# A change to a kernel

A Trainium2 kernel in raw Bass. Each change is traced through the code before it is run; then its result is given, and at the end why.

## The inputs

From the reference program:

~~~python
D_MODEL = 1024
BATCH = 1
SEQ = 2048
DEPTH = 1
GRID_W = 64
NA_W = D_MODEL // 2
NA_HEAD_DIM = 64
NA_HEADS = NA_W // NA_HEAD_DIM
NA_KH = 8
NA_KW = 16
ML_W = D_MODEL // 2
ML_HEADS = 4
ML_HEAD_DIM = ML_W // ML_HEADS
MIX_W = NA_W + ML_W
ML_CHUNK = 64
CONV_W = 5
EPS = 1e-6
IN_SPLITS = (NA_W,) * 4 + (ML_W,) * 5 + (ML_HEADS,) * 4
IN_W = 4 * NA_W + 5 * ML_W + 4 * ML_HEADS
HEAD_DIM = 64
MIX_WIDTH = D_MODEL
FOURIER_WIDTH = MIX_WIDTH // 2
ATTN_WIDTH = MIX_WIDTH - FOURIER_WIDTH
N_FOURIER_GROUPS = FOURIER_WIDTH // HEAD_DIM
N_SLOTS = ATTN_WIDTH // HEAD_DIM
DILATED_CONFIGS = ((128, 1), (512, 4), (2048, 16))
N_CFG = len(DILATED_CONFIGS)
N_ATTN_HEADS = N_SLOTS * N_CFG
QKV_WIDTH = N_ATTN_HEADS * HEAD_DIM
IN_WIDTH = 2 * FOURIER_WIDTH + 3 * QKV_WIDTH + ATTN_WIDTH
SPLIT_POINTS = tuple(int(p) for p in np.cumsum([FOURIER_WIDTH, FOURIER_WIDTH, QKV_WIDTH, QKV_WIDTH, QKV_WIDTH]))
NORM_EPS = 1e-6
MASK_VALUE = -1e30
_drawn_inputs = setup_inputs
def setup_inputs(seed=0):
    out = dict(first_inputs(seed))
    for name, value in second_inputs(seed + 1).items():
        if name != "x":
            out[name + "_2"] = value
    return out
def setup_inputs(seed=0):
    import zlib
    import numpy as np
    out = dict(_drawn_inputs(seed))
    spreads = {}
    factors = {'b_ada': 3.652,
     'norm_w': 2.731,
     'conv_b': 8.0,
     'rpb': 8.0,
     'ml_norm_w': 3.635,
     'norm_w_2': 6.355,
     'q_norm_w_2': 8.0,
     'k_norm_w_2': 8.0}
    for name, (base, spread) in spreads.items():
        noise = np.random.default_rng([zlib.crc32(name.encode()), seed]).standard_normal(out[name].shape)
        drawn = base * np.exp(spread * noise) if base else spread * noise
        out[name] = __import__('jax').numpy.asarray(drawn.astype(out[name].dtype))
    for name, factor in factors.items():
        out[name] = (out[name] * factor).astype(out[name].dtype)
    return out
~~~

## The kernel

This version passes the check below. Parts that the changes do not touch are left out, as marked.

~~~python
from contextlib import ExitStack
import numpy as np
import concourse.bass as bass
from concourse import mybir
F32 = mybir.dt.float32
ALU = mybir.AluOpType
ACT = mybir.ActivationFunctionType
P = 128
T = 2048
D = 1024
KC = D // P
TB = 512
NTB = T // TB
NT = T // P
HALF = D // 2
EPS = 1e-6
BIG = 1e30
GRID_W = 64
# ... lines 19 to 29 left out
NA_CG = GRID_W // NA_TC
# ... lines 31 to 34 left out
N_CFG = len(DILATIONS)
# ... lines 36 to 47 left out
def need(eng, sem, value):
    if value > 0:
        eng.wait_ge(sem, value)
# ... lines 51 to 58 left out
def modulate_and_norm(nc, t, hT, c_act, w_first, w_first_in):
    with ExitStack() as ctx:
        sems = []
        sb, ps, sem = open_memory(nc, ctx, sems)
        NB = 5
        h = KC // 2
        ada = sb("ada", [P, NB, h, TB])
        xg = sb("xg", [P, NTB, 4, D])
        ident = sb("ident0", [P, P])
        c_col = sb("c_col", [P, KC])
        b_col = sb("b_col", [P, 2 * KC])
        nw = sb("nw", [P, KC])
        one = sb("one0", [1, 1])
        mod = sb("mod", [P, 2 * KC])
        gain = sb("gain", [P, KC])
        epst = sb("eps0", [P, 1])
# ... lines 75 to 81 stand in the diff
        ps_x = ps("ps_x", [P, 4, TB])
        c_in = sem("m_c_in")
        ident_in = sem("m_ident_in")
        smalls = sem("m_smalls")
        ada_in = [sem(f"m_ada{i}") for i in range(NB)]
        x_in = [sem(f"m_x{i}") for i in range(NTB)]
# ... lines 88 to 94 left out
        summed = sem("m_summed")
        rooted = sem("m_rooted")
        recip = sem("m_recip")
        scaled = sem("m_scaled")
        turned = sem("m_turned")
        out_act = sem("m_out_act")
        out_dve = sem("m_out_dve")
# ... lines 102 to 107 stand in the diff
                def load(n):
                    j, i = divmod(n, 2)
                    need(sp, ada_used, n - NB + 1)
                    sp.dma_start(ada[:, n % NB], w_v[:, h * i:h * i + h, j * TB:(j + 1) * TB]).then_inc(ada_in[n % NB], 16)
                sp.dma_start(c_col[:], t["c"].rearrange("a (k p) -> p (a k)", p=P), allow_slow_non_contiguous=True).then_inc(c_in, 16)
                for n in range(6):
                    load(n)
                sp.dma_start(xg[:, 0], x_v[:, 0]).then_inc(x_in[0], 16)
                load(6)
                load(7)
# ... lines 118 to 146 stand in the diff
                    dve.wait_ge(rooted, g + 1)
                    nc.vector.reciprocal(rstd[:, 4 * g:4 * g + 4], root[:, 4 * g:4 * g + 4]).then_inc(recip, 1)
                    dve.wait_ge(recip, g + 1)
                    for j in range(4 * g, 4 * g + 4):
                        nc.vector.tensor_scalar(xg[:, g, j % 4], xg[:, g, j % 4], rstd[:, j:j + 1], None, ALU.mult).then_inc(scaled, 1)
                def row(j):
                    dve.wait_ge(ada_used, 2 * j + 2)
                    nc.vector.tensor_copy(mod_row[:, j * TB:(j + 1) * TB], ps_row[:, j % 2]).then_inc(row_out, 1)
                nc.vector.memset(epst[:], EPS).then_inc(eps_out, 1)
                nc.vector.memset(one[:], 1.0).then_inc(eps_out, 1)
                for j in range(N_ROWS - 1):
# ... lines 158 to 176 stand in the diff
                    pe.wait_ge(scaled, 4 * g + 4)
# ... lines 178 to 184 stand in the diff
                def modulation(j):
                    need(pe, row_out, j - 1)
                    for i in range(2):
                        n = 2 * j + i
                        pe.wait_ge(ada_in[n % NB], 16 * (n // NB + 1))
# ... lines 190 to 201 left out
                for g in range(NTB):
                    turn(g)
        clear(nc, sems, sems[0])
def mlstm(nc, t, hT, mix, c_act, w_first, w_first_in):
# ... lines 206 to 209 left out
    with ExitStack() as ctx:
# ... lines 211 to 213 left out
        K_, Q_, Z_, V_, O_ = range(NW)
# ... lines 215 to 221 left out
        og = sb("og", [P, NT, P])
# ... lines 223 to 248 left out
        raw = og[:, :, :].rearrange("p c l -> p (c l)")
# ... lines 250 to 259 left out
        gate_row = rb[0:1, :, :, :].rearrange("p a b l -> p (a b l)")[:, 0:D].rearrange("p (a n) -> p a n", n=TB)
# ... lines 261 to 291 left out
        out_act = sem("l_out_act")
        out_dve = sem("l_out_dve")
# ... lines 294 to 297 left out
        o_ready = sem("l_o_ready")
# ... lines 299 to 323 left out
        NB = 4 * NW
        NA = 4 * V_
# ... lines 326 to 331 left out
        def evicted(n):
            return (out_act, n + 1, NA) if n < NA else (out_dve, n - NA + 1, NB - NA)
        with nc.Block() as block:
            @block.sync
            def _(sp):
                def load(x, s):
                    if x > LAST:
                        return
                    if s == O_ and x == LAST:
                        sp.wait_ge(proj, NB * x + 4)
                    elif x > 0:
                        sp.wait_ge(proj, NB * (x - 1) + 4 * s + 4)
                    c0 = col[s] * HALF + heads[x] * P
                    sp.dma_start(weights(x, s), w_v[:, :, c0:c0 + P]).then_inc(w_in[s], 16)
                def fetch(x, b):
                    if x > LAST:
                        return
                    need(sp, decays, 4 * (NTB * x + b) - 4)
                    h = heads[x]
                    sp.dma_start(rb[:, b % 2], t["r_rows"][:, h, b * TB:(b + 1) * TB].partition_broadcast(P)).then_inc(rb_in[b % 2], 16)
                def fetch_bias(x):
                    if x > LAST:
                        return
                    need(sp, out_dve, (NB - NA) * x)
# ... lines 356 to 406 left out
                sp.dma_start(gate_row, t["b_ada"][0:1, 2 * D:3 * D].rearrange("a (m n) -> a m n", n=TB)).then_inc(gate_in, 16)
                sp.wait_ge(padded, 48)
                sp.wait_ge(gate_out, 2)
                sp.dma_start(t["gate_row"], rb[0:1, :, :, :].rearrange("p a b l -> p (a b l)")[:, 0:D]).then_inc(gate_stored, 16)
                sp.wait_ge(gate_stored, 16)
            @block.gpsimd
            def _(pool):
# ... lines 414 to 418 left out
                def combine(x, b):
                    n = NTB * x + b
                    pool.wait_ge(divided, n + 1)
                    pool.wait_ge(o_ready, x + 1)
                    nc.gpsimd.tensor_tensor(hn[:, b % 2, :, 0, 0:P], hn[:, b % 2, :, 0, 0:P], hn[:, b % 2, :, 1, 0:P], ALU.add).then_inc(both, 1)
                    pool.wait_ge(both, n + 1)
                    nc.gpsimd.tensor_tensor(og[:, 4 * b:4 * b + 4], og[:, 4 * b:4 * b + 4], hn[:, b % 2, :, 0, 0:P], ALU.mult).then_inc(gated, 1)
# ... lines 426 to 449 left out
            def _(pe):
                def project(x, m0, m1):
                    if x > LAST:
                        return
                    for m in range(m0, m1):
                        n, k = divmod(m, KC)
                        s = n // 4
                        if k == 0:
# ... lines 458 to 463 left out
                            if n >= 2:
                                done, value, each = evicted(n - 2)
                                pe.wait_ge(done, each * x + value)
                            elif x > 0:
                                done, value, each = evicted(NB + n - 2)
                                pe.wait_ge(done, each * (x - 1) + value)
# ... lines 470 to 474 left out
                def project_turned(x, n):
# ... lines 476 to 478 left out
                    done, value, each = evicted(n - 2)
                    pe.wait_ge(done, each * x + value)
                    w = weights(x, s)
                    for j in range(4):
                        c = 4 * (n % 4) + j
                        for k in range(KC):
                            last = nc.tensor.matmul(bank[n % 2][:, j * P:(j + 1) * P], hT[:, k, c * P:(c + 1) * P], w[:, k], start=(k == 0), stop=(k == KC - 1))
                    last.then_inc(proj, 1)
                def modulate(m0, m1):
                    for m in range(m0, m1):
                        n, k = divmod(m, KC)
                        if k == 0:
                            pe.wait_ge(ada_in[n], 16)
                            pe.wait_ge(out_dve, (NB - NA) * ML_HEADS)
# ... lines 493 to 495 left out
                def turn(x, i):
                    if i >= 2:
                        pe.wait_ge(k_weighed, 2 * (NS * x + i - 1))
                    elif x > 0:
                        pe.wait_ge(h_out, NTB * x)
# ... lines 501 to 503 left out
                def product(x, i):
                    pe.wait_ge(k_weighed, 2 * (NS * x + i + 1))
                    if i == 0:
                        pe.wait_ge(out_dve, (NB - NA) * x + 4)
# ... lines 508 to 527 left out
                def turn_out(x, b):
# ... lines 529 to 531 left out
                    else:
                        pe.wait_ge(h_out, NTB * x + b - 1)
                    for j in range(4):
                        last = nc.tensor.transpose(bank[2 + b % 2][:, j * P:(j + 1) * P], og[:, 4 * b + j], ident[:])
# ... lines 536 to 544 left out
                for tb in range(NTB):
                    for k in range(KC):
                        last = nc.tensor.matmul(bank[2 + tb][:], wg[:, k], hT[:, k, tb * TB:(tb + 1) * TB], start=(k == 0), stop=(k == KC - 1))
# ... lines 548 to 551 left out
                for n in range(GB):
                    if n >= 2:
                        pe.wait_ge(cols_out, n - 1)
                    for j in range(4):
                        dr, c = divmod(4 * n + j, NT)
# ... lines 557 to 564 left out
                for x in range(ML_HEADS):
                    for n in range(NA, NB):
# ... lines 567 to 592 left out
                    for b in range(NTB):
# ... lines 594 to 596 left out
            def _(act):
                def evict(x, n):
                    if x > LAST:
                        return
                    s, tb = divmod(n, 4)
# ... lines 602 to 604 left out
                    if s == Z_:
                        nc.scalar.activation(mix[:, h, b], bank[n % 2][:], ACT.Silu, bias=small[:, h, 4:5]).then_inc(out_act, 1)
                    else:
# ... lines 608 to 610 left out
                        nc.scalar.activation(pre[:, s, 2 + b.start:2 + b.stop], bank[n % 2][:], ACT.Identity, bias=small[:, h, bc:bc + 1]).then_inc(out_act, 1)
                def weigh(x, i):
# ... lines 613 to 615 left out
                    for dr, c in ((0, i), (1, NT - 1 - i)):
                        nc.scalar.activation(kw[:, i % 2, dr], bank[2 + i % 2][:, dr * P:(dr + 1) * P], ACT.Identity,
                                             scale=gates[:, c, dr, 3, h:h + 1]).then_inc(k_weighed, 1)
                def exps(x, c):
                    h = heads[x]
                    act.wait_ge(masked, 2 * (NTB * x + c // 4 + 1))
                    need(act, scored, NT * x + max(c - 1, 0))
                    for dr in range(2):
                        last = nc.scalar.activation(dm[:, c % 2, dr], rb[:, (c // 4) % 2, dr, (c % 4) * P:(c % 4 + 1) * P], ACT.Exp, bias=gates[:, c, dr, 0, h:h + 1])
                    last.then_inc(decays, 1)
                def scale_cross(x, c):
# ... lines 627 to 629 left out
                    for dr in range(2):
                        nc.scalar.activation(hbs[:, c % 2, dr], bank[4 + c % 2][:, dr * L:(dr + 1) * L], ACT.Identity,
                                             scale=gates[:, c, dr, 1, h:h + 1]).then_inc(cross_out, 1)
                def gate_rows(dr):
# ... lines 634 to 637 left out
                    nc.scalar.activation(q[64:68, :][:, way], m[rows, :], ACT.Exp, scale=-1.0).then_inc(rows_act, 1)
# ... lines 639 to 644 left out
                for tb in range(NTB):
                    act.wait_ge(gproj, tb + 1)
                    nc.scalar.activation(raw[:, tb * TB:(tb + 1) * TB], bank[2 + tb][:], ACT.Identity, bias=bg[:, 0:1]).then_inc(raw_out, 1)
# ... lines 648 to 650 left out
                nc.scalar.activation(la, la, ACT.Exp, scale=-1.0).then_inc(a, 1)
                act.wait_ge(a, 2)
                nc.scalar.activation(la, la, ACT.Ln, bias=one[0:36, 0:1]).then_inc(a, 1)
# ... lines 654 to 660 left out
                for n in range(7, NA):
                    evict(0, n)
                for x in range(ML_HEADS):
                    h = heads[x]
                    act.wait_ge(conv, n_conv * (2 * x + 1))
                    nc.scalar.activation(kT[:], kT[:], ACT.Silu, bias=small[:, h, 16:17]).then_inc(soft_k, 1)
                    act.wait_ge(conv, n_conv * (2 * x + 2))
# ... lines 668 to 677 stand in the diff
                    for c in range(NT):
                        if c + 1 < NT:
                            exps(x, c + 1)
                        scale_cross(x, c)
                        if c % 4 == 2:
                            evict(x + 1, 3 + c // 4)
# ... lines 684 to 686 left out
                    nc.scalar.activation(rs[:, 0], mv[:, :, 1], ACT.Sqrt, bias=epst[:, 0:1]).then_inc(rooted, 1)
                    for n in range(9, NA):
                        evict(x + 1, n)
            @block.vector
            def _(dve):
                def convolve(x, s, j):
# ... lines 693 to 698 left out
                    if j == 0:
                        dve.wait_ge(out_act, NA * x + 4 * s + 4)
                        need(dve, qk if s == K_ else crossed, NT * x)
                        last = nc.vector.tensor_scalar(dst[:], pre[:, s, 0:T], wj, None, ALU.mult)
                    else:
                        dve.wait_ge(conv, n_conv * (2 * x + s) + j)
                        last = nc.vector.scalar_tensor_tensor(out=dst[:], in0=pre[:, s, j:j + T], scalar=wj, in1=dst[:], op0=ALU.mult, op1=ALU.add)
                    last.then_inc(conv, 1)
                def put(x, n):
                    if x > LAST:
                        return
                    s, b = divmod(n, 4)
                    dve.wait_ge(proj, NB * x + n + 1)
                    if n == NA:
                        dve.wait_ge(vo_in, 16 * (x + 1))
                        need(dve, inside, NT * x)
                    elif s == O_ and b == 0:
                        need(dve, h_turned, NTB * x)
                    dst = v1[:, 4 * b:4 * b + 4, 0:P] if s == V_ else og[:, 4 * b:4 * b + 4]
                    bias = vo_b[:, s - V_].unsqueeze(1).broadcast_to([P, 4, P])
                    nc.vector.tensor_tensor(dst, bank[n % 2][:, :].rearrange("p (c l) -> p c l", l=P), bias, ALU.add).then_inc(out_dve, 1)
                def scale_keys(x):
# ... lines 721 to 723 left out
                    nc.vector.tensor_scalar(kT[:], kT[:], float(P) ** -0.5, None, ALU.mult).then_inc(k_ready, 1)
                def carry(x, i):
# ... lines 726 to 729 left out
                    for dr, c, nxt in ((0, i, i + 1), (1, NT - 1 - i, NT - 2 - i)):
                        nc.vector.scalar_tensor_tensor(out=state[:, nxt, dr], in0=state[:, c, dr], scalar=decay[:, dr, c, h:h + 1],
                                                       in1=bank[4 + i % 2][:, dr * L:(dr + 1) * L], op0=ALU.mult, op1=ALU.add).then_inc(carried, 1)
                def score(x, c):
# ... lines 734 to 736 left out
                    nc.vector.tensor_tensor(sd[:, c % 2], bank[2 + c % 2][:, 0:P].unsqueeze(1).broadcast_to([P, 2, P]), dm[:, c % 2], ALU.mult).then_inc(scored, 1)
                def moments(x, g):
                    dve.wait_ge(gated, NTB * x + g + 1)
                    for c in range(4 * g, 4 * g + 4):
                        nc.vector.bn_stats(stats[:, c], og[:, c]).then_inc(stat, 1)
# ... lines 742 to 744 left out
                def add_up(x, c):
                    g, j = divmod(c, 4)
                    dve.wait_ge(inside, NT * x + c + 1)
                    dve.wait_ge(cross_out, 2 * (NT * x + c + 1))
                    if j == 0:
                        need(dve, gated, NTB * x + max(g - 1, 0))
                    nc.vector.tensor_tensor(hn[:, g % 2, j], bank[6 + c % 2][:, 0:2 * L].rearrange("p (d l) -> p d l", l=L), hbs[:, c % 2], ALU.add).then_inc(summed, 1)
                def divide(x, g):
# ... lines 753 to 755 left out
                    n0 = 3 * (NTB * x + g)
                    nc.vector.scalar_tensor_tensor(out=den[:, 0], in0=raw, scalar=-1.0, in1=raw, op0=ALU.mult, op1=ALU.max).then_inc(dens, 1)
# ... lines 758 to 763 left out
                    nc.vector.tensor_tensor(body, body, den[:, 2].rearrange("p c d -> p (c d)").unsqueeze(2).broadcast_to([P, 8, P]), ALU.mult).then_inc(divided, 1)
                def put_head(x, b):
                    h = heads[x]
                    dve.wait_ge(h_turned, NTB * x + b + 1)
                    m = mix[:, h, b * TB:(b + 1) * TB]
                    nc.vector.scalar_tensor_tensor(out=m, in0=bank[2 + b % 2][:], scalar=small[:, h, 17:18], in1=m, op0=ALU.mult, op1=ALU.mult).then_inc(h_out, 1)
                def values(x):
                    convolve(x, Q_, 0)
                    put(x, NA)
                    convolve(x, Q_, 1)
                    convolve(x, Q_, 2)
                    put(x, NA + 1)
                    convolve(x, Q_, 3)
                    convolve(x, Q_, 4)
                    for n in range(NA + 2, NB):
                        put(x, n)
                        if n == NA + 3:
# ... lines 781 to 784 left out
                dve.wait_ge(raw_out, NTB)
# ... lines 786 to 795 left out
                nc.vector.tensor_tensor_scan(bsum, fresh, lf, 0.0, ALU.mult, ALU.add).then_inc(d, 1)
# ... lines 797 to 809 left out
                for k in range(GB):
                    dve.wait_ge(gturned, k + 1)
                    dr, c = divmod(4 * k, NT)
# ... lines 813 to 822 left out
                for x in range(ML_HEADS):
# ... lines 824 to 835 left out
                    moments(x, NTB - 1)
# ... lines 837 to 839 left out
                    for c in range(NT):
                        nc.vector.tensor_scalar(og[:, c], og[:, c], mv[:, c, 0:1], rs[:, 1, c:c + 1], ALU.subtract, ALU.mult).then_inc(normed, 1)
# ... lines 842 to 848 left out
                    for b in range(NTB):
# ... lines 850 to 866 left out
class GridTail:
# ... lines 868 to 895 left out
    def scale(self, nc, dve, g, part):
        dve.wait_ge(self.inv_in, 32 * (2 * g + part + 1))
        cols = self.o[:, part * (T // 2):(part + 1) * (T // 2)]
        nc.vector.tensor_tensor(cols, cols, self.vT[:, 0:T // 2], ALU.mult).then_inc(self.scaled, 1)
    def mix_row(self, nc, dve, row, g):
        dve.wait_ge(self.scaled, 2 * g + 2)
        nc.vector.tensor_tensor(row, self.o[:], row, ALU.mult).then_inc(self.mixed, 1)
    def widen(self, nc, pool):
# ... lines 904 to 906 left out
        nc.gpsimd.tensor_tensor(wide, self.fold[:, :].unsqueeze(1).broadcast_to([P, NU, h2]), self.inv[:, :].unsqueeze(2).broadcast_to([P, NU, h2]), ALU.mult).then_inc(self.inv_wide, 1)
    def spread_rows(self, c):
        return self.vT.rearrange("p (k c q) -> p c k q", c=NA_CG, q=P // 2)[:, c]
    def scale_last(self, nc, dve, mix, bank):
        g = PAIRS - 1
        for c in range(NA_CG):
# ... lines 913 to 915 left out
            nc.vector.tensor_tensor(dst, dst, src, ALU.mult).then_inc(self.scaled, 1)
        dve.wait_ge(self.scaled, 2 * g + NA_CG)
        for cols in (slice(0, TB), slice(TB, T)):
            nc.vector.tensor_tensor(mix[:, g, cols], self.o[:, cols], mix[:, g, cols], ALU.mult).then_inc(self.mixed, 1)
def grid_attention(nc, t, hT, mix, shared, late):
# ... lines 921 to 930 left out
    def copies_upto(eng, g, k, j=0):
        mine = [[copier(kk, jj) == eng for jj in range(jobs[kk])] for kk in range(NA_RG)]
        return g * sum(map(sum, mine)) + sum(map(sum, mine[:k])) + (sum(mine[k][:j]) if k < NA_RG else 0)
    with ExitStack() as ctx:
# ... lines 935 to 986 left out
        turned = sem("n_turned")
# ... lines 988 to 994 left out
        scale = float(GRID_W) ** -0.5
# ... lines 996 to 1014 left out
        with nc.Block() as block:
            @block.sync
            def _(sp):
                def load(n, i):
                    if n > 0:
                        last = 2 * n - 1
                        sp.wait_ge(made, 4 * (n - 1) + {0: 1, 1: 3, 3: 3, 2: 4}[i])
                        if i != 1:
                            sp.wait_ge(prod, product_no(last, {0: 1, 2: 3, 3: 6}[i]))
                    g, vz = divmod(n, 2)
                    c0 = ((1, 0), (3, 2))[vz][i % 2] * HALF + g * P
                    k0 = h * (i // 2)
                    sp.dma_start(raw[:, i], w_v[:, k0:k0 + h, c0:c0 + P]).then_inc(raw_w[i], 16)
# ... lines 1028 to 1049 left out
                for m in range(4):
                    sp.dma_start(small[:, m], t["b_in"][0, m * HALF:(m + 1) * HALF].rearrange("(h p) -> p h", p=P), allow_slow_non_contiguous=True).then_inc(consts, 16)
# ... lines 1052 to 1088 left out
            def _(pool):
# ... lines 1090 to 1148 left out
                for g in range(PAIRS):
                    for vz in range(2):
# ... lines 1151 to 1156 left out
                        if vz == 0:
                            if g == 0:
                                pool.wait_ge(consts, 16 * 9)
                                nc.gpsimd.tensor_scalar(small[:, 0], small[:, 0], -scale, None, ALU.mult).then_inc(once, 1)
# ... lines 1161 to 1172 left out
            def _(pe):
# ... lines 1174 to 1235 left out
                def turns(g, k):
                    n = len(keys[k][0])
                    for j in range(jobs[k]):
# ... lines 1239 to 1247 left out
                        last.then_inc(turned, 1)
# ... lines 1249 to 1320 left out
            def _(act):
                def exps(g, k, unit):
# ... lines 1323 to 1326 left out
                    if k >= 2:
                        act.wait_ge(turned, jobs_upto(g, k - 1))
# ... lines 1329 to 1332 left out
                    nc.scalar.activation(prob[:, (NA_CG * k + unit) % 8, 0:wide], sneg[:, n % 3, 0:wide], ACT.Exp,
                                         bias=negmax[:, NA_CG * k + unit:NA_CG * k + unit + 1], scale=-1.0, accum_out=total[:, NA_CG * k + unit:NA_CG * k + unit + 1]).then_inc(exped, 1)
# ... lines 1335 to 1351 left out
                def write_b(f, b):
# ... lines 1353 to 1358 left out
                    if f % 4 < 2:
                        for r in range(2):
                            dst = q[:, NA_CG * (2 * tb + r):NA_CG * (2 * tb + r + 1)].rearrange("p c (i x) -> p i c x", x=NA_TC)[:, :, :, ::-1]
                            last = nc.scalar.activation(dst, src[:, r * TB // 2:(r + 1) * TB // 2].rearrange("p (i c x) -> p i c x", c=NA_CG, x=NA_TC), ACT.Identity,
                                                        bias=small[:, 0, g:g + 1], scale=-scale)
# ... lines 1364 to 1415 left out
            def _(dve):
                def bias(g, k, unit):
# ... lines 1418 to 1548 left out
def project_first(nc, t, mix_na, shared, hT, late):
# ... lines 1550 to 1553 left out
    with ExitStack() as ctx:
# ... lines 1555 to 1566 left out
        nw = sb("a_nw", [P, KC])
# ... lines 1568 to 1594 left out
        turned = sem("a_turned")
# ... lines 1596 to 1613 left out
        with nc.Block() as block:
# ... lines 1615 to 1627 left out
                def load(b):
                    sp.dma_start(y[:, b % NS], x_src[b]).then_inc(x_in[b % NS], 16)
# ... lines 1630 to 1802 left out
            def _(dve):
                def put(b):
                    for n in range(2):
                        dve.wait_ge(turned, 2 * b + n + 1)
                        nc.vector.tensor_tensor(hT[:, 4 * n:4 * n + 4, b * P:(b + 1) * P], bank[6 + n][:, :].rearrange("p (k q) -> p k q", q=P),
                                                nw[:, 4 * n:4 * n + 4].unsqueeze(2).broadcast_to([P, 4, P]), ALU.mult).then_inc(out, 1)
# ... lines 1809 to 1830 left out
                def norm(b):
# ... lines 1832 to 1835 left out
                    nc.vector.scalar_tensor_tensor(out=rows, in0=rows, scalar=st[:, b, 2:3], in1=fw_b[:], op0=ALU.mult, op1=ALU.mult).then_inc(normed, 1)
# ... lines 1837 to 1907 left out
                def load(b):
                    sp.dma_start(y[b % NX], x_src[b]).then_inc(x_in[b % NX], 16)
# ... lines 1910 to 2059 left out
class SevenProducts:
    STEPS = 7
    BANKS = 4
    def __init__(self, nc, ctx, sems, hT):
        sb, ps, sem = open_memory(nc, ctx, sems)
        self.hT = hT
# ... lines 2066 to 2093 left out
    def load(self, sp, t, n, i):
        if n > 0:
            sp.wait_ge(self.made, 4 * n)
            if i != 1:
                sp.wait_ge(self.prod, 14 * (n - 1) + self.STEPS + {0: 1, 2: 3, 3: 6}[i])
        c0 = self.columns(n)[i % 2]
        k0 = KC // 2 * (i // 2)
        w_v = t["w_in_2"].rearrange("(k p) n -> p k n", p=P)
        sp.dma_start(self.raw[:, i], w_v[:, k0:k0 + KC // 2, c0:c0 + P]).then_inc(self.raw_in[i], 16)
# ... lines 2103 to 2118 left out
    def first_sums(self, eng, engine, j, done):
# ... lines 2120 to 2123 left out
        eng.wait_ge(done, 1)
        engine.tensor_tensor(s2, s1, a11, ALU.subtract).then_inc(done, 1)
    def last_sums(self, eng, engine, j, done):
        a11, a12, a21 = self.cut(0, 2 * j), self.cut(KC // 2, 2 * j), self.cut(0, 2 * j + 1)
        engine.tensor_tensor(a21, a11, a21, ALU.subtract).then_inc(done, 1)
        eng.wait_ge(done, 2)
# ... lines 2130 to 2164 left out
    def add(self, nc, dve, bank, n, j, i, dst=None):
# ... lines 2166 to 2197 left out
class Combine:
# ... lines 2199 to 2272 left out
    def factors_pool(self, nc, pool, g):
# ... lines 2274 to 2279 left out
        nc.gpsimd.tensor_tensor(self.stat[:, 1], self.stat[:, 1], self.part[:], ALU.mult).then_inc(self.pool, 1)
# ... lines 2281 to 2284 left out
    def weights_pool(self, nc, pool, g):
        U = T // (P // 2)
        pool.wait_ge(self.dve, g + 1)
        nc.gpsimd.tensor_tensor(self.part[:], self.part[:], self.den[:, 1].unsqueeze(1).broadcast_to([P, N_CFG, U]), ALU.mult).then_inc(self.pool, 1)
    def combine(self, nc, pool, g, m, dst=None):
        i = m % 2
        n = self.PIECES * g + m
        alpha, others, gate = self.alpha[i], self.others[i], self.gate[i]
        own = self.o[:, m * self.NQ:(m + 1) * self.NQ]
        pool.wait_ge(self.piece_in[i], 64 * (n // 2 + 1))
        nc.gpsimd.tensor_tensor(others, others, alpha[:, 1:3], ALU.mult).then_inc(self.weighed, 1)
        nc.gpsimd.tensor_tensor(own, own, alpha[:, 0], ALU.mult).then_inc(self.weighed, 1)
        pool.wait_ge(self.weighed, 2 * n + 2)
        nc.gpsimd.tensor_tensor(own, own, others[:, 0], ALU.add).then_inc(self.summed, 1)
        pool.wait_ge(self.summed, 2 * n + 1)
        nc.gpsimd.tensor_tensor(own, own, others[:, 1], ALU.add).then_inc(self.summed, 1)
        pool.wait_ge(self.summed, 2 * n + 2)
        nc.gpsimd.tensor_tensor(own if dst is None else dst, own, gate, ALU.mult).then_inc(self.mixed, 1)
def dilated_attention(nc, t, seven, late):
# ... lines 2304 to 2306 left out
    NB = U // BU
    NA = PAIRS * N_CFG
# ... lines 2309 to 2321 left out
    def copied_by(eng, a, k):
        mine = lambda c, kk: sum(copier(c, kk, j) == eng for j in range(banks_of(c, kk)))
# ... lines 2324 to 2326 left out
    with ExitStack() as ctx:
# ... lines 2328 to 2340 left out
        bias = sb("bias6", [P, 2, N_CFG, wide])
# ... lines 2342 to 2372 left out
        turned = sem("d_turned")
# ... lines 2374 to 2382 left out
        def output(e):
            j, what = divmod(e, 4)
            src = (seven.x[:], seven.y[:], seven.z[:], seven.u[:, j])[what]
            return src, what in (0, 3), 2 * j + (0, 1, 0, 1)[what]
        with nc.Block() as block:
            @block.sync
            def _(sp):
                def load(n, *which):
                    if n < 5 * PAIRS:
                        for i in which:
                            seven.load(sp, t, n, i)
                def fetch_bias(g):
                    need(sp, biased, U * N_CFG * g)
                    sp.dma_start(bias[:, 0], t["alibi"][g]).then_inc(bias_in, 16)
                    for h in range(2):
                        sp.dma_start(bias[h * half:(h + 1) * half, 1], t["alibi"][g, (1 - h) * half:(2 - h) * half]).then_inc(bias_in, 16)
                def store_stats(a):
                    g, c = a // N_CFG, cfg(a)
                    sp.wait_ge(exped, U * (a + 1))
                    for n, what in enumerate((negmax, total)):
                        dst = t["stats"][g, n, c].rearrange("h (b e q r) -> h e q r b", e=2, q=half, r=DILATIONS[c])
                        src = what[:, c].rearrange("p (r b e) -> p e r b", e=2, r=DILATIONS[c])
                        for h in range(2):
                            for e in range(2):
                                rows = slice(half, P) if (h + e) % 2 else slice(0, half)
                                sp.dma_start(dst[h, e], src[rows, e], allow_slow_non_contiguous=True).then_inc(late.st_stored, 16)
# ... lines 2409 to 2434 left out
                for m, name in enumerate(("q_norm_w_2", "k_norm_w_2")):
                    sp.dma_start(qk_w[:, m], t[name].rearrange("(m s) d -> (s d) m", s=2), allow_slow_non_contiguous=True).then_inc(consts, 16)
                for g in range(PAIRS):
# ... lines 2438 to 2445 left out
                    else:
# ... lines 2447 to 2454 left out
                        load(n + 1, 0)
                        late.store_alpha(sp, t, g - 1)
                        late.fetch_alpha(sp, t, g - 1, 0)
                        late.fetch_alpha(sp, t, g - 1, 1)
                        load(n + 1, 2)
# ... lines 2460 to 2468 stand in the diff
                        late.keep_piece(sp, t, g - 1, 3)
                        load(n + 2, 1)
                        late.fetch_piece(sp, t, g - 1, 6)
                        late.keep_piece(sp, t, g - 1, 4)
                        late.fetch_piece(sp, t, g - 1, 7)
# ... lines 2474 to 2503 left out
            def _(pool):
# ... lines 2505 to 2518 left out
                nc.gpsimd.tensor_scalar(qk_w[:, 0], qk_w[:, 0], -float(half) ** -0.5, None, ALU.mult).then_inc(once, 1)
# ... lines 2520 to 2523 left out
                for n in range(5 * PAIRS):
                    g, p = divmod(n, 5)
                    mixing = g > 0 and p < 2
                    for j in range(2):
                        if n > 0 or j > 0:
                            join(n, j, 1)
# ... lines 2530 to 2538 stand in the diff
                            join(n, j, 2)
                        if mixing and p == 0:
# ... lines 2541 to 2546 stand in the diff
                            late.combine(nc, pool, g - 1, 6)
                        elif mixing:
                            pool.wait_ge(late.mixed, late.PIECES * g)
                            nc.gpsimd.memset(prob, 0.0).then_inc(zeroed, 1)
                    if n + 1 < 5 * PAIRS:
                        seven.make(nc, pool, n + 1)
                    if mixing and p == 0:
                        late.combine(nc, pool, g - 1, 2)
                        late.combine(nc, pool, g - 1, 3)
                seven.restore(nc, pool, 5 * PAIRS)
            @block.tensor
            def _(pe):
# ... lines 2559 to 2568 left out
                def turn_values(a, m):
# ... lines 2570 to 2578 left out
                    for j in range(4):
                        res, at = divmod((4 * m + j) * P, T // dil)
# ... lines 2581 to 2601 left out
                def turns(a, k):
                    c = cfg(a)
                    jobs = blocks_of(c, k)
                    for j in range(banks_of(c, k)):
# ... lines 2606 to 2613 left out
                        last.then_inc(turned, 1)
                def values(a, k):
# ... lines 2616 to 2623 left out
                    for n, (u, _, v) in enumerate(jobs):
                        j, i = divmod(n, 4)
# ... lines 2626 to 2692 left out
                for a in range(NA):
# ... lines 2694 to 2697 left out
                for step in range(3):
                    tail(NA - 1, step)
            @block.scalar
            def _(act):
# ... lines 2702 to 2711 left out
                def root(a, e):
                    act.wait_ge(ssq, 8 * a + e + 1)
                    need(act, ready, 8 * a + e - 1)
                    nc.scalar.activation(rt[:, e % 2], bank[S_BANK][:], ACT.Ln, bias=epst[:, 0:1], scale=1.0 / half).then_inc(rooted, 1)
                    act.wait_ge(rooted, 8 * a + e + 1)
                    nc.scalar.activation(rt[:, e % 2], rt[:, e % 2], ACT.Exp, scale=-0.5).then_inc(recip, 1)
                def hold(n, j, i):
                    if n > 0 or j > 0:
                        m, jj = (n, 0) if j == 1 else (n - 1, 1)
                        g, p = divmod(m, 5)
# ... lines 2722 to 2730 left out
                def exps(a, k, i):
# ... lines 2732 to 2741 left out
                    nc.scalar.activation(prob[:, u % (2 * BU), off:off + n], sneg[:, (U * a + u) % 6, 0:n], ACT.Exp,
                                         bias=negmax[:, c, u:u + 1], scale=-1.0, accum_out=total[:, c, u:u + 1]).then_inc(exped, 1)
                def copies(a, k):
                    c = cfg(a)
                    for j in range(banks_of(c, k)):
                        if copier(c, k, j) == "act":
                            n = len(blocks_of(c, k)[4 * j:4 * j + 4]) * P
                            act.wait_ge(turned, turned_by(a, k) + j + 1)
# ... lines 2750 to 2822 left out
            def _(dve):
                def add(n, j, i, dst=None):
                    seven.add(nc, dve, bank, n, j, i, dst)
                def norm(a, e):
# ... lines 2827 to 2837 left out
                    nc.vector.scalar_tensor_tensor(out=dst, in0=by_residue(src, dil), scalar=wt, in1=by_residue(rt[:, e % 2], dil),
                                                   op0=ALU.mult, op1=ALU.mult).then_inc(ready, 1)
# ... lines 2840 to 2848 left out
                def copies(a, k):
                    c = cfg(a)
                    for j in range(banks_of(c, k)):
                        if copier(c, k, j) == "dve":
                            n = len(blocks_of(c, k)[4 * j:4 * j + 4]) * P
                            dve.wait_ge(turned, turned_by(a, k) + j + 1)
# ... lines 2855 to 2950 left out
class FourierTail:
    def __init__(self, nc, ctx, hT, room, sems):
# ... lines 2953 to 3003 left out
    def mix_blocks(self, nc, dve, mix):
        g = PAIRS - 1
        for tb in range(NTB):
            cols = slice(tb * TB, (tb + 1) * TB)
            nc.vector.tensor_tensor(mix[:, g, cols], self.u[:, cols], mix[:, g, cols], ALU.mult).then_inc(self.mixed, 1)
def fourier(nc, t, hT, mix, mix_att, w, late, tail):
# ... lines 3010 to 3015 left out
    with ExitStack() as ctx:
# ... lines 3017 to 3036 left out
        out_act = sem("f_out_act")
# ... lines 3038 to 3049 left out
        with nc.Block() as block:
# ... lines 3051 to 3100 left out
            def _(pe):
                for g in range(PAIRS):
# ... lines 3103 to 3130 left out
                    pe.wait_ge(out_act, 8 * g + 4)
# ... lines 3132 to 3136 left out
                    pe.wait_ge(out_act, 8 * g + 8)
# ... lines 3138 to 3152 left out
            def _(act):
                late.factors_act(nc, act, last_pair)
                for g in range(PAIRS):
                    for n in range(8):
# ... lines 3157 to 3159 left out
                        if s == U_:
                            need(act, mixed, g)
                            nc.scalar.copy(u[:, b], bank[U_BANK[tb]][:]).then_inc(out_act, 1)
                        else:
                            if g == 1 and tb == 0:
                                act.wait_ge(late.mixed, late.PIECES * PAIRS)
                            nc.scalar.activation(mix[:, g, b], bank[tb][:], ACT.Silu).then_inc(out_act, 1)
                        if n == 3:
                            act.wait_ge(out_act, 8 * g + 4)
# ... lines 3169 to 3183 left out
            def _(dve):
# ... lines 3185 to 3187 left out
                for g in range(PAIRS):
# ... lines 3189 to 3194 left out
                    if g < last_pair:
                        tail.join(nc, dve, bank, g)
                        dve.wait_ge(out_act, 8 * g + 8)
# ... lines 3198 to 3201 left out
def shape_constants():
# ... lines 3203 to 3233 left out
    scale = 1.0 / np.sqrt(T * half)
# ... lines 3235 to 3239 left out
def build(nc, t):
    with ExitStack() as ctx:
        sb, _, _ = open_memory(nc, ctx)
        hT = sb("hT", [P, KC, T])
# ... lines 3244 to 3259 left out
        late = Combine(nc, ctx, sems)
# ... lines 3261 to 3296 left out
~~~

## The check

Each version is built for the chip and then run in the instruction-level simulator with its race detector on. The run must end, and the outputs must be finite and agree with the reference within bounds. A version can fail by a data race, a semaphore race, a deadlock, NaN or inf, wrong values, a read of memory that it has not written, or a refusal by the build. The simulator fills memory that was never written with NaN and refuses most reads of bytes that still belong to an earlier tile. The race detector takes semaphore waits and drains, with what follows from them, as order. Queue order serves between TensorE's matmuls and transposes, except in the row-tile case below; on another engine it does not order a compute instruction's write after an earlier compute instruction's read, whatever the distance. It also counts as data races, when nothing orders them, two engines on one PSUM bank and 32-partition quadrant, reads included; two matmuls from different row tiles of one tiling mode into one bank and quadrant; and two Pool instructions in which different Q7 cores both read or both write the same 16 partitions, the cores being counted from each operand's start partition. A wait on an engine's compute instruction covers its earlier compute instructions. Most reads of SBUF or PSUM bytes last written under another tensor's name are refused, padding included.

## Change 1, to the kernel above

~~~diff
--- before.py
+++ after.py
@@ -75,7 +75,7 @@
         ssq = sb("ssq0", [P, NT])
         root = sb("root0", [P, NT])
         rstd = sb("rstd0", [P, NT])
-        junk = hT[:, 0, 0:D]
+        junk = hT[:, 0, T - D:T]
         mod_row = hT[0:1, KC - 1]
         ps_mod = ps("ps_mod", [P, TB])
         ps_row = ps("ps_row", [1, 2, TB])
@@ -102,6 +102,11 @@
         x_v = t["x"].rearrange("a (g j p) d -> p (a g) j d", p=P, j=4)
         w_v = t["w_ada"].rearrange("a (k p) n -> p (a k) n", p=P)
         N_ROWS = 2 * D // TB
+        def reader(g, k):
+            h = KC // 2
+            if g in (0, 3):
+                return ("act" if k % 2 == 0 else "dve"), (0 if g == 0 else 3 * h) + k // 2 + 1
+            return ("dve", h + k + 1) if g == 1 else ("act", h + k + 1)
         with nc.Block() as block:
             @block.sync
             def _(sp):
@@ -118,29 +123,36 @@
                 sp.dma_start(ident[:], t["ident"]).then_inc(ident_in, 16)
                 for g in range(1, NTB):
                     sp.dma_start(xg[:, g], x_v[:, g]).then_inc(x_in[g], 16)
-                    if g == 1:
-                        sp.dma_start(b_col[:], t["b_ada"][:, 0:2 * D].rearrange("a (k p) -> p (a k)", p=P), allow_slow_non_contiguous=True).then_inc(smalls, 16)
-                        sp.dma_start(nw[:], t["norm_w"].rearrange("a (k p) -> p (a k)", p=P), allow_slow_non_contiguous=True).then_inc(smalls, 16)
                 w_in = t["w_in"].rearrange("a (k p) n -> p (a k) n", p=P)
                 c0 = 5 * HALF + (ML_HEADS - 1) * P
                 sp.dma_start(w_first, w_in[:, :, c0:c0 + P]).then_inc(w_first_in, 16)
             @block.scalar
             def _(act):
+                nc.scalar.dma_start(b_col[:], t["b_ada"][:, 0:2 * D].rearrange("a (k p) -> p (a k)", p=P), allow_slow_non_contiguous=True).then_inc(smalls, 16)
+                nc.scalar.dma_start(nw[:], t["norm_w"].rearrange("a (k p) -> p (a k)", p=P), allow_slow_non_contiguous=True).then_inc(smalls, 16)
                 act.wait_ge(c_in, 16)
                 nc.scalar.activation(c_act[:], c_col[:], ACT.Silu).then_inc(silu_c, 1)
                 act.wait_ge(eps_out, 2)
-                for g in range(NTB):
+                def square_up(g):
                     act.wait_ge(x_in[g], 16)
                     for j in range(4 * g, 4 * g + 4):
                         need(act, summed, j)
                         nc.scalar.activation(junk, xg[:, g, j % 4], ACT.Square, accum_out=ssq[:, j:j + 1]).then_inc(summed, 1)
                     act.wait_ge(summed, 4 * g + 4)
                     nc.scalar.activation(root[:, 4 * g:4 * g + 4], ssq[:, 4 * g:4 * g + 4], ACT.Sqrt, bias=epst[:, 0:1], scale=1.0 / D).then_inc(rooted, 1)
+                def read_out(g):
+                    for k in range(KC):
+                        if reader(g, k)[0] == "act":
+                            act.wait_ge(turned, KC * g + k + 1)
+                            nc.scalar.activation(hT[:, k, g * TB:(g + 1) * TB], ps_x[:, k % 4], ACT.Identity, bias=mod[:, k:k + 1], scale=gain[:, k:k + 1]).then_inc(out_act, 1)
+                square_up(0)
+                square_up(1)
                 act.wait_ge(gain_out, 1)
-                for g in range(NTB):
-                    for k in range(0, KC, 2):
-                        act.wait_ge(turned, KC * g + k + 1)
-                        nc.scalar.activation(hT[:, k, g * TB:(g + 1) * TB], ps_x[:, k % 4], ACT.Identity, bias=mod[:, k:k + 1], scale=gain[:, k:k + 1]).then_inc(out_act, 1)
+                read_out(0)
+                square_up(2)
+                square_up(3)
+                for g in range(1, NTB):
+                    read_out(g)
             @block.vector
             def _(dve):
                 def scale_rows(g):
@@ -158,19 +170,21 @@
                     row(j)
                 scale_rows(0)
                 row(N_ROWS - 1)
+                scale_rows(1)
                 dve.wait_ge(smalls, 32)
                 dve.wait_ge(mod_turned, 1)
                 nc.vector.tensor_tensor(mod[:], ps_mod[:, 0:2 * KC], b_col[:], ALU.add).then_inc(mod_out, 1)
                 dve.wait_ge(mod_out, 1)
                 nc.vector.scalar_tensor_tensor(out=gain[:], in0=mod[:, KC:2 * KC], scalar=1.0, in1=nw[:], op0=ALU.add, op1=ALU.mult).then_inc(gain_out, 1)
                 dve.wait_ge(gain_out, 1)
-                scale_rows(1)
                 for g in range(NTB):
-                    if 0 < g < NTB - 1:
-                        scale_rows(g + 1)
-                    for k in range(1, KC, 2):
-                        dve.wait_ge(turned, KC * g + k + 1)
-                        nc.vector.tensor_scalar(hT[:, k, g * TB:(g + 1) * TB], ps_x[:, k % 4], gain[:, k:k + 1], mod[:, k:k + 1], ALU.mult, ALU.add).then_inc(out_dve, 1)
+                    for k in range(KC):
+                        if reader(g, k)[0] == "dve":
+                            dve.wait_ge(turned, KC * g + k + 1)
+                            nc.vector.tensor_scalar(hT[:, k, g * TB:(g + 1) * TB], ps_x[:, k % 4], gain[:, k:k + 1], mod[:, k:k + 1], ALU.mult, ALU.add).then_inc(out_dve, 1)
+                    if g == 1:
+                        scale_rows(2)
+                        scale_rows(3)
             @block.tensor
             def _(pe):
                 def turn(g):
@@ -178,7 +192,8 @@
                     for k in range(KC):
                         n = KC * g + k - 4
                         if n >= 0:
-                            pe.wait_ge(out_act if k % 2 == 0 else out_dve, n // 2 + 1)
+                            eng, value = reader(*divmod(n, KC))
+                            pe.wait_ge(out_act if eng == "act" else out_dve, value)
                         for j in range(4):
                             last = nc.tensor.transpose(ps_x[:, k % 4, j * P:(j + 1) * P], xg[:, g, j, k * P:(k + 1) * P], ident[:])
                         last.then_inc(turned, 1)
@@ -668,10 +683,11 @@
                     nc.scalar.activation(qT[:], qT[:], ACT.Silu, bias=small[:, h, 15:16]).then_inc(soft_q, 1)
                     if x == 0:
                         act.wait_ge(d, 14)
-                    act.wait_ge(out_dve, (NB - NA) * (x + 1))
-                    nc.scalar.activation(og[:], og[:], ACT.Sigmoid).then_inc(o_ready, 1)
                     for i in range(NS):
                         weigh(x, i)
+                        if i == 1:
+                            act.wait_ge(out_dve, (NB - NA) * (x + 1))
+                            nc.scalar.activation(og[:], og[:], ACT.Sigmoid).then_inc(o_ready, 1)
                         if i > 3 and i % 4 == 0:
                             evict(x + 1, i // 4 - 1)
                     exps(x, 0)
@@ -2460,9 +2476,9 @@
                         fetch_bias(g)
                         late.fetch_piece(sp, t, g - 1, 2)
                         late.keep_piece(sp, t, g - 1, 0)
+                        load(n + 1, 3)
                         late.fetch_piece(sp, t, g - 1, 3)
                         late.keep_piece(sp, t, g - 1, 1)
-                        load(n + 1, 3)
                         late.fetch_piece(sp, t, g - 1, 4)
                         late.keep_piece(sp, t, g - 1, 2)
                         late.fetch_piece(sp, t, g - 1, 5)
@@ -2530,9 +2546,6 @@
                         if mixing and p == 0:
                             if j == 0:
                                 late.factors_pool(nc, pool, g - 1)
-                            else:
-                                pool.wait_ge(out, NB * N_CFG * g)
-                                late.combine(nc, pool, g - 1, 0)
                         elif mixing:
                             late.combine(nc, pool, g - 1, 4 if j == 0 else 7)
                         if n > 0 or j > 0:
@@ -2541,6 +2554,8 @@
                             if j == 0:
                                 late.weights_pool(nc, pool, g - 1)
                             else:
+                                pool.wait_ge(out, NB * N_CFG * g)
+                                late.combine(nc, pool, g - 1, 0)
                                 late.combine(nc, pool, g - 1, 1)
                         elif mixing and j == 0:
                             late.combine(nc, pool, g - 1, 5)
~~~

### Trace

1. The diff, hunk by hunk.
- `junk` moves from hT[:, 0, 0:1024] to hT[:, 0, 1024:2048].
- `reader(g, k)` is new. It gives the engine that empties ps_x bank k % 4, and the count on out_act or out_dve.
- The b_col and nw loads move from the sync queue to the scalar queue, still on `smalls`.
- ScalarE runs square_up(0), square_up(1), read_out(0), square_up(2), square_up(3), then read_out(1..3).
- VectorE runs scale_rows(1) before the gain work, and scale_rows(2) and (3) after the reads of group 1.
- TensorE's bank-free wait uses `reader`.
- mlstm: the Sigmoid over og and its out_dve wait move behind weigh(x, 1).
- dilated, sync: load(n + 1, 3) moves ahead of fetch_piece 3 and keep_piece 1.
- dilated, pool: the `out` wait and combine 0 move behind join(n, 1, 2).

2. Counts of `reader`, with h = 4. Group 0: ScalarE k = 0,2,4,6 gives 1,2,3,4, and VectorE k = 1,3,5,7 gives 1,2,3,4. Group 1: VectorE gives 5..12. Group 2: ScalarE gives 5..12. Group 3: 12 + k//2 + 1 gives 13..16 on each. Each engine's loop issues its reads in that order and increments once per read, so the values match. The totals stay at 16 and 16, as with the old even/odd split, and all 32 blocks of hT are written.

3. PSUM bank reuse. TensorE at (g, k) takes n = 8g + k - 4, whose bank is also k % 4. At g = 0, k = 4, n = 0 waits for out_act 1. At g = 1, k = 0, n = 4 waits for out_act 3. At g = 2, k = 0, n = 12 is reader(1, 4), out_dve 9. At g = 3, k = 7, n = 27 is reader(3, 3), out_dve 14. Can ScalarE and VectorE meet on one bank at a hand-over, say bank 0 at (1, 4) and (2, 0)? ScalarE's read waits for turned 17, whose transposes come after TensorE saw out_dve 9. That chain orders the pair.

4. `junk` against the hT writers. While square_up(2) and (3) write hT[:, 0, 1024:2048], VectorE may be writing group 1, columns 512..1023. These are disjoint. The old slice would have overlapped here. The later writers of the junk bytes are (2, 0) and (3, 0), both ScalarE. Is same-engine write after write ordered? square_up(3) contains `act.wait_ge(summed, 4 * g + 4)`, that is 16, so all squares have finished. Between squares, `need(act, summed, j)` holds, also across read_out(0), where j = 8.

5. `mod_row` is hT[0:1, 7, 0:2048], read by TensorE into ps_mod. VectorE writes k = 7 only after `dve.wait_ge(mod_turned, 1)`. ScalarE's first write to k = 7 is at group 2, after gain_out, which follows that wait. Moving scale_rows(1) writes only xg and rstd.

6. Can the new order stop? VectorE at scale_rows(1) waits for rooted 2. ScalarE reaches it through c_in, x_in[0], x_in[1], eps_out and its own `summed` counts alone, before its gain_out wait. ScalarE then waits for gain_out, which needs mod_turned. Row N_ROWS - 1 was copied before scale_rows(1), so TensorE has its rows. read_out(0) needs turned 1..7, which scaled 4 and both engines' group 0 reads allow. VectorE's group 1 reads need turned 9..16. These need scaled 8 (done) and the group 0 reads. scale_rows(2) waits for rooted 3, which ScalarE gives after read_out(0), with no VectorE help beyond that. Group 2's turns then need scaled 12. No cycle appears.

7. xg is scaled in place after ScalarE's squares. `rooted` g + 1 follows summed 4g + 4, and `dve.wait_ge(rooted, g + 1)` stays. reciprocal and recip counts still run g = 0,1,2,3.

8. The moved small loads. b_col and nw are read only after `dve.wait_ge(smalls, 32)`. Two DMAs share the semaphore, but the only printed wait is for the full sum of 32, so no partial count is used. The Trainium skill's DMA page says ScalarE may issue hardware-generated DMAs, and these are plain, uncast copies into SBUF. The order between queues does not matter here.

9. Sigmoid in mlstm. The out_dve wait for 8(x + 1) used to stand before weigh(x, 0) too. Which accesses lost cover? weigh reads bank 2 + i % 2 and `gates`, and writes kw. At x = 0, `act.wait_ge(d, 14)` remains ahead of it. The VectorE lines that fill gates and place d 14 are left out. The wait stands directly before the gate use, but its full coverage is not printed. For kw at x > 0, weigh's own waits are left out. TensorE's turn(x, 0) waits for h_out 4x and is issued after the previous head's products. A wait on that turn would cover them.

10. Sigmoid against its neighbours. It still waits for all eight puts of head x, and the pool still waits for `o_ready`. Can weigh 0 and 1 hang without it? turn(x, 0) and (x, 1) have no printed wait on o_ready. Formerly all V and O puts had to finish before any k_weighed of head x, so TensorE could not need k_weighed for them. Giving 4 increments earlier only loosens that. In-place og is read next by combine, behind o_ready.

11. Pool in dilated, p = 0, j = 1. Old order: join 1, out wait, combine 0, join 2, combine 1. New: join 1, join 2, out wait, combine 0, combine 1. combine 0 keeps its wait directly ahead. join(n, 1, 2) loses it. Does that join overwrite something the previous pair still reads? join's body is left out. The j = 0 joins at the same n run with no such wait printed, but they handle the preceding half, so that alone settles nothing. The printed `output` sources are seven's x, y, z and u, not combine's `own`, and no printed line shows join touching o or prob. The combine order 0,1,2,... and its counts 2n + 1 and 2n + 2 are unchanged.

12. Could sync and pool block each other? Sync at keep_piece 0 plausibly waits for combine 0, which now needs join(n, 1, 2). That join deals with the second half of n, whose weights were loaded long before. Pool made n in the previous trip, and the product's joins now stand ahead of combine 0. fetch_piece 3 is needed by combine 3, which follows make(n + 1). That make needs the load just moved earlier. Combine 1 uses piece 1, which belongs before piece 2 in the sequence. raw[:, 3] is still guarded by both waits in `load`. No cycle shows.

13. Weighing. The riskiest printed access is the junk write during VectorE's group 1 reads. It is closed by disjoint columns and by the `summed` wait for 16 before ScalarE's own writes. The remaining doubt is join(n, 1, 2) without the `out` wait, then gates before weigh 0, both resting partly on omitted lines. If either failed, it would be a data race. The printed lines show no fault, so the forecast is a pass.

Verdict before the run: it passes the check (chance of passing: 82 in 100).

### Result

The version passed the check. It also gave the right result on a Trainium2 chip.

## Why change 1 passed

A near version failed with a data race:

~~~text
RaceCondition: Single-core race (core 0)
WRITE(hT) without proper synchronization with prior op WRITE(hT) which is Activation instruction #18, but this WRITE is only synchronized with Activation instructions through #16.
Prior Instruction I-109 : ACT Activation wait:S[m_summed]>=8 out=[dt.float32@hT_set:[[16384, 128], [1, 1024]], dt.float32@ssq0_set+8:[[16, 128], [1, 1]]] in=[dt.float32@xg_set+8192:[[16384, 128], [1, 1024]], 0, 1, 0] func=ActivationFunctionType.Square  update:S[m_summed]++1
[cut]
~~~

From that version to this one:

~~~diff
--- before.py
+++ after.py
@@ -76,5 +76,5 @@
         root = sb("root0", [P, NT])
         rstd = sb("rstd0", [P, NT])
-        junk = hT[:, 0, 0:D]
+        junk = hT[:, 0, T - D:T]
         mod_row = hT[0:1, KC - 1]
         ps_mod = ps("ps_mod", [P, TB])
~~~

`square_up(2)` and `square_up(3)` now run after `read_out(0)`. Each square writes its 1024 discarded values to `junk`, so those bytes must not belong to a block that is finished or being written. `junk = hT[:, 0, T - D:T]` is columns 1024 to 2047 of chunk 0. VectorE's group 1 write at k = 0 covers columns 512 to 1023. The later writers of the junk bytes are (2, 0) and (3, 0), both ScalarE, behind `act.wait_ge(summed, 4 * g + 4)` with value 16.

The near version had `junk = hT[:, 0, 0:D]`. The message names the square with `S[m_summed]>=8` and input offset 8192, which is j = 8. The unnamed second write is likely VectorE's at (1, 0). Its `turned` wait reaches TensorE's wait for out_act 3. With the two ScalarE DMAs counted, that is 2 + 1 + 4 + 1 + 4 + 1 + 3 = 16 instructions, and the j = 8 square is the 18th, as in the message. The old slice would also have overwritten the finished columns 0 to 511 from `read_out(0)`.

The deciding rule comes from the message: a write needs a semaphore chain that covers the other engine's write to the same bytes. In SBUF, disjoint columns remove the need.

The trace in hindsight. The forecast was right. Step 4 decided it: it found that the old slice would overlap VectorE's group 1 write, that the new one does not, and that `summed` 16 stands before ScalarE's own writes. The recount agrees: reader(1, 4) gives 9, reader(3, 3) gives 14, each engine makes 16 reads, NB - NA is 8, and load(n + 1, 3) waits for prod 14n + 13. Steps 9, 11 and 12 rested partly on left-out lines: weigh's waits, the body of join, keep_piece, and the guess that weights were loaded "long before". The pass settles for the checker that the Sigmoid move, the later `out` wait and the earlier load neither race nor stop; the chip run gave the right result.

To carry over. When work that writes discarded results into part of an output buffer is moved past the first real writes, compare its columns with every block written before and during it, by each engine. Then find the wait that orders it before the later owners of those columns.
